# A change to a kernel

A Trainium2 kernel in Tile for eight cores. Each change is traced through the code before it is run; then its result is given, and at the end why.

## The inputs

From the reference program:

~~~python
D_MODEL = 1024
BATCH = 1
SEQ = 256
DEPTH = 2
EXPAND = 2
MIX_W = EXPAND * D_MODEL
A_W = MIX_W // 2
B_W = MIX_W - A_W
POOL_WINDOWS = (2, 4, 8, 16)
POOL_GROUPS = len(POOL_WINDOWS)
POOL_CH = A_W // POOL_GROUPS
CONV_K = 31
IN0_W = A_W + 2 * B_W + MIX_W
HEAD_DIM = 64
N_HEADS = D_MODEL // HEAD_DIM
ATT_W = N_HEADS * HEAD_DIM
IN1_W = 4 * ATT_W
MOBA_BLOCK = 256
MOBA_TOPK = 3
Q_CHUNK = 32
N_EVEN = (DEPTH + 1) // 2
N_ODD = DEPTH // 2
EPS = 1e-6
kernel_name = "hybrid_pool_conformer_moba_block"
_drawn_inputs = setup_float32
def setup_float32(seed: int = 0) -> dict:
    key = jax.random.key(0)
    ks = jax.random.split(key, 20)
    f32 = jnp.float32
    nrm = lambda k, shape, scale: jax.random.normal(k, shape, f32) * scale
    return {
        "x": nrm(ks[0], (BATCH, SEQ, D_MODEL), 1.0),
        "norm0_g": 1.0 + nrm(ks[1], (N_EVEN, D_MODEL), 0.05),
        "w_in0": nrm(ks[2], (N_EVEN, D_MODEL, IN0_W), D_MODEL ** -0.5),
        "pool_w": nrm(ks[3], (N_EVEN, POOL_GROUPS, POOL_CH, POOL_CH), POOL_CH ** -0.5),
        "pool_scale": 1.0 + nrm(ks[4], (N_EVEN, A_W), 0.1),
        "conv_w": nrm(ks[5], (N_EVEN, CONV_K, B_W), CONV_K ** -0.5),
        "conv_b": nrm(ks[6], (N_EVEN, B_W), 0.02),
        "cnorm_g": 1.0 + nrm(ks[7], (N_EVEN, B_W), 0.05),
        "cnorm_b": nrm(ks[8], (N_EVEN, B_W), 0.02),
        "w_out0": nrm(ks[9], (N_EVEN, MIX_W, D_MODEL), 0.5 * MIX_W ** -0.5),
        "norm1_g": 1.0 + nrm(ks[10], (N_ODD, D_MODEL), 0.05),
        "w_in1": nrm(ks[11], (N_ODD, D_MODEL, IN1_W), D_MODEL ** -0.5),
        "q_norm_g": 1.0 + nrm(ks[12], (N_ODD, HEAD_DIM), 0.05),
        "k_norm_g": 1.0 + nrm(ks[13], (N_ODD, HEAD_DIM), 0.05),
        "w_out1": nrm(ks[14], (N_ODD, ATT_W, D_MODEL), 0.5 * ATT_W ** -0.5),
    }
def setup_float32(seed=0):
    import zlib
    import numpy as np
    out = dict(_drawn_inputs(seed))
    spreads = {}
    factors = {'norm0_g': 3.293,
     'pool_scale': 3.115,
     'conv_b': 8.0,
     'cnorm_g': 7.703,
     'cnorm_b': 8.0,
     'norm1_g': 6.1,
     'q_norm_g': 8.0,
     'k_norm_g': 8.0}
    for name, (base, spread) in spreads.items():
        noise = np.random.default_rng([zlib.crc32(name.encode()), seed]).standard_normal(out[name].shape)
        drawn = base * np.exp(spread * noise) if base else spread * noise
        out[name] = __import__('jax').numpy.asarray(drawn.astype(out[name].dtype))
    for name, factor in factors.items():
        out[name] = (out[name] * factor).astype(out[name].dtype)
    return out
def setup_inputs():
    return {k: jnp.asarray(v).astype(jnp.bfloat16) for k, v in setup_float32(0).items()}
~~~

## The kernel

This version passes the check below.

~~~python
import numpy as np
import ml_dtypes
from concourse import mybir
import concourse.bass as bass
F16 = mybir.dt.float16
BF = mybir.dt.bfloat16
F32 = mybir.dt.float32
ALU = mybir.AluOpType
ACT = mybir.ActivationFunctionType
AX = mybir.AxisListType
CORES = ("core_a", "core_b", "hbm")
EPS = 1e-6
SC = 16.0
NEG = -1e30
def input_shard_spec():
    return {
        "pool_w": (None, ("core_a", "core_b"), None, "hbm"),
        "pool_scale": (None, CORES),
        "conv_w": (None, None, CORES),
        "conv_b": (None, CORES),
        "cnorm_g": (None, CORES),
        "cnorm_b": (None, CORES),
        "w_out0": (None, None, CORES),
        "norm1_g": (None, CORES),
        "w_out1": (None, None, CORES),
    }
def _constants():
    bf = ml_dtypes.bfloat16
    pool = np.zeros((4, 256, 256), np.float32)
    for g, w in enumerate((2, 4, 8, 16)):
        for t in range(256):
            lo = max(t + 1 - w, 0)
            pool[g, lo:t + 1, t] += 1.0 / (t + 1 - lo)
            pool[g, t, t] -= 1.0
    slopes = np.exp2(-8.0 * np.arange(1, 17, dtype=np.float32) / 16).astype(np.float32)
    ab = slopes[:, None] * np.arange(256, dtype=np.float32)[None, :]
    hi = ab.astype(bf)
    mid = (ab - hi.astype(np.float32)).astype(bf)
    lo_ = (ab - hi.astype(np.float32) - mid.astype(np.float32)).astype(bf)
    row = np.stack([hi, mid, lo_], 0).reshape(3, 8, 512).transpose(1, 0, 2).copy()
    return pool.astype(np.float16), row
def kernel(tc, ins, outs):
    nc = tc.nc
    out = outs[0]
    pool_np, row_np = _constants()
    pm_d = nc.inline_tensor(pool_np, name="cst_pm")
    row_d = nc.inline_tensor(row_np, name="cst_row")
    V, A, P, G, S = nc.vector, nc.scalar, nc.tensor, nc.gpsimd, nc.sync
    with tc.sbuf_pool(name="sb", bufs=1) as sb, tc.psum_pool(name="ps", bufs=7) as pp, \
            tc.psum_pool(name="pw", bufs=1) as pwp:
        def T(shape, dt, name):
            return sb.tile(shape, dt, name=name)
        def PS(shape, dt=F32):
            return pp.tile(shape, dt, name="psum", tag="psum")
        stall = T([128, 8, 4], F32, "stall")
        s1all = T([128, 8, 2], F32, "s1all")
        ya_all = [T([128, 8, 128], F16, f"ya_all{n}") for n in range(2)]
        yb_all = [T([128, 8, 128], F16, f"yb_all{n}") for n in range(2)]
        h1 = [T([128, 8, 128], F16, f"h1_{n}") for n in range(2)]
        y1all = [T([128, 8, 128], F16, f"y1all{n}") for n in range(2)]
        oall = [T([128 if n == 0 else 64, 8, 128], BF, f"oall{n}") for n in range(3)]
        bufs = [stall, s1all] + ya_all + yb_all + h1 + y1all + oall
        with tc.collective(replica_groups=[list(range(8))], shared_outs=[b[:] for b in bufs], sems=len(bufs)) as cc, \
                tc.manual_schedule():
            sems = list(cc.sems)
            def gather(dst, src, spread=False):
                r = sems.pop()
                if spread:
                    inc = cc.remote_dma_broadcast_einops(dst[:], src, remote_sem=r, repeat="R (a k) f -> S (R a) k f", sizes={"k": 8})
                else:
                    inc = cc.remote_dma_broadcast_einops(dst[:], src, remote_sem=r, repeat="R p f -> S p R f")
                cc.wait_inc(r, inc, acquire=[dst[:]])
            hs = [slice(0, 128), slice(128, 256)]
            c1 = [slice(0, 1), slice(1, 2)]
            xt = T([128, 2, 1024], BF, "xt")
            xr = ins["x"][0].rearrange("(n p) d -> p n d", p=128)
            S.dma_start(out=xt[:, :, 0:512], in_=xr[:, :, 0:512])
            pid = S.partition_id()
            rows_a = T([8, 128], BF, "rows_a")
            A.dma_start(out=rows_a[:], in_=ins["norm0_g"][0].rearrange("(k p) -> k p", p=128))
            A.dma_start(out=xt[:, :, 512:1024], in_=xr[:, :, 512:1024])
            rows_b = T([31, 128], BF, "rows_b")
            A.dma_start(out=rows_b[:], in_=ins["conv_w"][0])
            A.preload_act_table_set("silu_and_others")
            wrm = T([128, 256], BF, "wrm")
            V.memset(wrm[:], 0.0)
            pdum = pwp.tile([128, 256], F32, name="pdum")
            def warm(n):
                for _ in range(n):
                    P.matmul(pdum[:], lhsT=wrm[:, 0:128], rhs=wrm[:], start=True, stop=True, skip_group_check=True)
            idf = T([128, 128], F32, "idf")
            G.memset(idf[:], 1.0)
            G.affine_select(out=idf[:], in_=idf[:], pattern=[[-1, 128]], compare_op=ALU.is_equal, fill=0.0, base=0, channel_multiplier=1)
            idb = T([128, 128], BF, "idb")
            V.tensor_copy(idb[:], idf[:])
            zi = T([128, 164], F16, "zi")
            V.memset(zi[:], 0.0)
            idh = zi[:, 30:158]
            V.tensor_copy(idh, idf[:])
            id4 = T([128, 32], BF, "id4")
            for q in range(4):
                sl = slice(q * 32, q * 32 + 32)
                V.tensor_copy(id4[sl, :], idf[sl, sl])
            nhalf = T([128, 2], F32, "nhalf")
            V.memset(nhalf[:], -0.5)
            onesf = T([128, 1], F32, "onesf")
            V.memset(onesf[:], 1.0)
            ones3 = T([128, 128], BF, "ones3")
            V.memset(ones3[:], 1.0)
            onesh = T([128, 128], F16, "onesh")
            V.memset(onesh[:], 1.0)
            win = ins["w_in0"][0].rearrange("(k p) (c n) -> p k c n", p=128, c=5)
            wb = T([128, 8, 2, 128], BF, "wb")
            for lo in (0, 4):
                for c in (1, 0):
                    S.dma_start(out=wb[:, lo:lo + 4, c], in_=win[:, lo:lo + 4, 1 + c, bass.ds(pid * 128, 128)])
            wa = T([128, 8, 256], BF, "wa")
            for lo in (0, 4):
                S.dma_start(out=wa[:, lo:lo + 4], in_=win[:, lo:lo + 4, 0, bass.ds((pid // 2) * 256, 256)])
            wz = T([128, 2, 8, 128], BF, "wz")
            pw = T([128, 2, 128], BF, "pw")
            pm = T([128, 2, 256], F16, "pm")
            for j in range(2):
                for lo in (0, 4):
                    S.dma_start(out=wz[:, j, lo:lo + 4], in_=win[:, lo:lo + 4, 3 + j, bass.ds(pid * 128, 128)])
                if j == 0:
                    S.dma_start(out=pw[:], in_=ins["pool_w"][0, 0].rearrange("(p j) e -> p j e", j=2))
                    S.dma_start(out=pm[:], in_=pm_d[bass.ds(pid // 2, 1)].rearrange("o (j p) t -> p (o j) t", p=128))
            wo0 = T([128, 2, 8, 128], BF, "wo0")
            win1 = ins["w_in1"][0].rearrange("(k p) (c n) -> p k c n", p=128, c=4)
            w1 = T([128, 4, 8, 128], BF, "w1")
            wo1 = T([128, 8, 128], BF, "wo1")
            alr = T([128, 512], BF, "alr")
            G.memset(alr[:], 0.0)
            def load_wo0(j):
                S.dma_start(out=wo0[:, j], in_=ins["w_out0"][0, j * 1024:(j + 1) * 1024].rearrange("(p k) d -> p k d", k=8))
            def load_w1(c, lo, n=4, gate=True):
                if gate is True:
                    V.memset(w1[0:1, c, lo, 0:1], 0.0)
                elif gate is not False:
                    V.tensor_copy(w1[0:1, c, lo, 0:1], gate)
                S.dma_start(out=w1[:, c, lo:lo + n], in_=win1[:, lo:lo + n, c, bass.ds(pid * 128, 128)])
            load_wo0(1)
            S.dma_start(out=alr[0:3, :], in_=row_d[bass.ds(pid, 1)].rearrange("o r k -> r (o k)"))
            load_w1(0, 0, 4, False)
            rows_d = T([1, 128], BF, "rows_d")
            G.dma_start(out=rows_d[:], in_=ins["conv_b"][:, :])
            rows_c = T([6, 128], BF, "rows_c")
            for j, nm_ in enumerate(["cnorm_g", "cnorm_b", "pool_scale", "norm1_g"]):
                G.dma_start(out=rows_c[j:j + 1, :], in_=ins[nm_][:, :])
            for j, nm_ in enumerate(["q_norm_g", "k_norm_g"]):
                G.dma_start(out=rows_c[4 + j:5 + j, :].rearrange("o (h d) -> o h d", h=2), in_=ins[nm_][:, :].unsqueeze(1).to_broadcast([1, 2, 64]))
            warm(11)
            pss = PS([128, 8], BF)
            P.transpose(pss[:], rows_a[:], idb[0:8, 0:8])
            g0 = T([128, 8], F32, "g0")
            V.tensor_scalar(out=g0[:], in0=pss[:], scalar1=1.0 / SC, scalar2=None, op0=ALU.mult)
            ssq = T([128, 2, 2], F32, "ssq")
            junk = T([128, 4, 512], BF, "junk")
            hT = T([128, 8, 256], F16, "hT")
            pst = []
            psw = None
            def evict(k):
                V.tensor_scalar(out=hT[:, k], in0=pst[k // 2][:, k % 2], scalar1=g0[:, k:k + 1], scalar2=None, op0=ALU.mult)
            for d in range(2):
                for k in range(4 * d, 4 * d + 4):
                    if k % 2 == 0:
                        pst.append(PS([128, 2, 256], BF))
                    for n in range(2):
                        P.transpose(pst[k // 2][:, k % 2, hs[n]], xt[:, n, k * 128:(k + 1) * 128], idb[:])
                if d == 0:
                    psw = PS([128, 33])
                    for b in range(4):
                        for q in range(4):
                            P.matmul(psw[32 * q:32 * q + 32, 8 * b:8 * b + 8], lhsT=rows_b[:, 32 * b:32 * b + 32], rhs=idb[0:31, q:q + 29:4], start=True, stop=True, skip_group_check=True)
                for n in range(2):
                    A.activation(junk[:, 2 * d + n], xt[:, n, d * 512:(d + 1) * 512], ACT.Square, scale=1.0 / 256, accum_out=ssq[:, d, n:n + 1])
            P.matmul(psw[:, 32:33], lhsT=rows_d[:], rhs=ones3[0:1, 0:1], start=True, stop=True, skip_group_check=True)
            for k in range(6):
                evict(k)
            ms = T([128, 2], F32, "ms")
            V.scalar_tensor_tensor(out=ms[:], in0=ssq[:, 0], scalar=4 * EPS / (SC * SC), in1=ssq[:, 1], op0=ALU.add, op1=ALU.add)
            evict(6)
            evict(7)
            r0h = T([128, 2], F32, "r0h")
            G.tensor_tensor(out=r0h[:], in0=ms[:], in1=nhalf[:], op=ALU.pow)
            pidg = G.partition_id()
            xc = T([128, 2, 128], BF, "xc")
            G.tensor_copy(xc[:], xt[:, :, bass.ds(pidg * 128, 128)])
            mkq = T([128, 4, 128], BF, "mkq")
            G.memset(mkq[:], 0.0)
            G.affine_select(out=mkq[:, 2:4], in_=mkq[:, 2:4], pattern=[[0, 2], [1, 128]], compare_op=ALU.is_ge, fill=NEG, base=0, channel_multiplier=-1)
            mqk = T([128, 2, 2, 128], BF, "mqk")
            G.memset(mqk[:], 0.0)
            G.affine_select(out=mqk[:, :, 1], in_=mqk[:, :, 1], pattern=[[0, 2], [-1, 128]], compare_op=ALU.is_ge, fill=NEG, base=0, channel_multiplier=1)
            w4 = T([128, 8, 4], BF, "w4")
            cbias = T([128, 1], F32, "cbias")
            V.tensor_copy(w4[:].rearrange("p i b -> p b i"), psw[:, 0:32].rearrange("p (b i) -> p b i", b=4))
            V.tensor_copy(cbias[:], psw[:, 32:33])
            dg = T([128, 32, 32], BF, "dg")
            def diag(lo, hi):
                V.tensor_tensor(out=dg[:, lo:hi], in0=id4[:].unsqueeze(1).to_broadcast([128, hi - lo, 32]), in1=w4[:].rearrange("p i b -> p (i b)")[:, lo:hi].unsqueeze(2).to_broadcast([128, hi - lo, 32]), op=ALU.mult)
            pbb = [PS([128, 2, 128]) for n in range(2)]
            for k in range(4):
                for n in range(2):
                    P.matmul(pbb[n][:], lhsT=hT[:, k, hs[n]], rhs=wb[:, k], start=(k == 0), stop=False, skip_group_check=True)
            for c in (1, 0):
                for k in range(4, 8):
                    for n in range(2):
                        P.matmul(pbb[n][:, c], lhsT=hT[:, k, hs[n]], rhs=wb[:, k, c], start=False, stop=(k == 7), skip_group_check=True)
            pu = [PS([128, 284]) for b in range(4)]
            diag(0, 32)
            th = T([128, 2, 128], F32, "th")
            uT = T([128, 2, 128], F16, "uT")
            zir = T([128, 2, 164], F16, "zir")
            for n in range(2):
                A.activation(th[:, n], pbb[n][:, 1], ACT.Tanh, scale=r0h[:, c1[n]])
                V.tensor_scalar(out=zir[:, n], in0=zi[:], scalar1=r0h[:, c1[n]], scalar2=None, op0=ALU.mult)
            for n in range(2):
                V.scalar_tensor_tensor(out=uT[:, n], in0=th[:, n], scalar=1.0, in1=pbb[n][:, 0], op0=ALU.add, op1=ALU.mult)
            psa = []
            def aproj(j, lo, hi):
                if lo == 0:
                    psa.append(PS([128, 256]))
                for k in range(lo, hi):
                    P.matmul(psa[j][:], lhsT=wa[:, k, j::2], rhs=hT[:, k], start=(k == 0), stop=(k == 7))
            aproj(0, 0, 4)
            for n in range(2):
                P.matmul(pdum[:, hs[n]], lhsT=onesh[:], rhs=zir[:, n, 30:158], start=True, stop=True, skip_group_check=True)
            aproj(1, 0, 2)
            u4 = T([128, 4, 284], F16, "u4")
            for b in range(4):
                for n in range(2):
                    for q in range(4):
                        sl = slice(q, 158) if n == 0 else slice(30, 156 + q)
                        lo = 0 if n == 0 else 158 - q
                        P.matmul(pu[b][32 * q:32 * q + 32, lo:lo + sl.stop - sl.start], lhsT=uT[:, n, 32 * b:32 * b + 32], rhs=zir[:, n, sl], start=True, stop=True, skip_group_check=True)
                if b % 2 == 0:
                    V.tensor_copy(u4[:, b], pu[b][:, 0:284])
                else:
                    A.copy(u4[:, b], pu[b][:, 0:284])
            aproj(0, 4, 7)
            a16 = T([128, 2, 256], F16, "a16")
            rb = T([128, 256], F32, "rb")
            A.activation(rb[:], pdum[:], ACT.Copy, scale=2.0)
            pc = [PS([128, 128]) for n in range(2)]
            for n in range(2):
                for i in range(8):
                    for b in range(4):
                        P.matmul(pc[n][32 * b:32 * b + 32, :], lhsT=dg[:, 4 * i + b], rhs=u4[:, b, 4 * i + n * 128:4 * i + n * 128 + 128], start=(i == 0), stop=(i == 7), skip_group_check=True)
            c16 = T([128, 2, 128], F16, "c16")
            csq = T([128, 2, 128], BF, "csq")
            for n in range(2):
                V.tensor_scalar(out=c16[:, n], in0=pc[n][:], scalar1=cbias[:], scalar2=None, op0=ALU.add)
            A.activation(csq[:, 0], c16[:, 0], ACT.Square)
            V.tensor_tensor(out=csq[:, 1], in0=c16[:, 1], in1=c16[:, 1], op=ALU.mult)
            idb16 = T([128, 128], BF, "idb16")
            V.tensor_scalar(out=idb16[:], in0=idf[:], scalar1=1.0 / SC, scalar2=None, op0=ALU.mult)
            z = T([128, 2, 256], F32, "z")
            sz = T([128, 2, 256], F32, "sz")
            tot = T([128, 2, 2], F32, "tot")
            qv = T([128, 1, 2], F32, "qv")
            vv = T([128, 2], F32, "vv")
            mean = T([128, 2], F32, "mean")
            rs = T([128, 2], F32, "rs")
            ln = T([128, 2, 128], F16, "ln")
            yb = T([128, 2, 128], F32, "yb")
            y = T([128, 2, 256], F16, "y")
            b16 = T([128, 2, 128], F16, "b16")
            psz = {}
            def zproj(j, lo, hi):
                if lo == 0:
                    psz[j] = PS([128, 256])
                for k in range(lo, hi):
                    P.matmul(psz[j][:], lhsT=wz[:, j, k], rhs=hT[:, k], start=(k == 0), stop=(k == 7))
            def zact(j, n=None):
                cols = slice(0, 256) if n is None else hs[n]
                V.tensor_tensor(out=z[:, j, cols], in0=psz[0][:] if n is None else psz1[n][:], in1=rb[:, cols], op=ALU.mult)
                A.activation(sz[:, j, cols], z[:, j, cols], ACT.Silu)
            st = T([128, 4], F32, "st")
            pst4 = PS([128, 4])
            def stat(n):
                P.matmul(pst4[:, n:n + 1], lhsT=c16[:, n], rhs=onesh[:, 0:1], start=True, stop=True, skip_group_check=True)
            def statq(n):
                P.matmul(pst4[:, 2 + n:3 + n], lhsT=csq[:, n], rhs=ones3[:, 0:1], start=True, stop=True, skip_group_check=True)
            aproj(0, 7, 8)
            aproj(1, 2, 4)
            A.copy(a16[:, 0], psa[0][:])
            stat(0)
            statq(0)
            stat(1)
            aproj(1, 4, 5)
            statq(1)
            V.tensor_copy(st[:], pst4[:])
            gather(stall, st[:])
            V.memset(wo0[0:1, 0, 0, 0:1], 0.0)
            load_wo0(0)
            load_w1(0, 4)
            load_w1(1, 0)
            load_w1(1, 4, 2)
            aproj(1, 5, 8)
            psv = PS([128, 6], BF)
            P.transpose(psv[:], rows_c[:], idb[0:6, 0:6])
            vec = T([128, 6], F32, "vec")
            V.tensor_copy(vec[:], psv[:])
            cng, cnb, psc, g1, qkg = (T([128, 1], F32, nm) for nm in ("cng", "cnb", "psc", "g1", "qkg"))
            V.tensor_scalar(out=cng[:], in0=vec[:, 0:1], scalar1=32.0, scalar2=None, op0=ALU.mult)
            V.tensor_copy(cnb[:], vec[:, 1:2])
            A.copy(a16[:, 1], psa[1][:])
            zproj(0, 0, 4)
            psb = [PS([128, 128]) for n in range(2)]
            for n in range(2):
                for j in range(2):
                    P.matmul(psb[n][:], lhsT=a16[:, j, hs[n]], rhs=pw[:, j], start=(j == 0), stop=(j == 1))
                A.activation(b16[:, n], psb[n][:], ACT.Copy, scale=r0h[:, c1[n]])
            zproj(0, 4, 8)
            V.tensor_reduce(out=tot[:].rearrange("p a b -> p (a b)"), in_=stall[:].rearrange("p r f -> p f r"), axis=AX.X, op=ALU.add)
            V.scalar_tensor_tensor(out=qv[:, 0], in0=tot[:, 0], scalar=-1.0 / 1024, in1=tot[:, 0], op0=ALU.mult, op1=ALU.mult)
            V.tensor_tensor(out=vv[:], in0=qv[:, 0], in1=tot[:, 1], op=ALU.add)
            V.tensor_scalar(out=vv[:], in0=vv[:], scalar1=0.0, scalar2=1024 * EPS, op0=ALU.max, op1=ALU.add)
            G.tensor_tensor(out=rs[:], in0=vv[:], in1=nhalf[:], op=ALU.pow)
            V.tensor_scalar(out=mean[:], in0=tot[:, 0], scalar1=1.0 / 1024, scalar2=None, op0=ALU.mult)
            V.tensor_scalar(out=psc[:], in0=vec[:, 2:3], scalar1=2.0 / SC, scalar2=None, op0=ALU.mult)
            V.tensor_copy(g1[:], vec[:, 3:4])
            V.scalar_tensor_tensor(out=qkg[:], in0=vec[:, 4:5], scalar=0.125, in1=vec[:, 5:6], op0=ALU.mult, op1=ALU.mult)
            pcT = PS([128, 2, 128], F16)
            for n in range(2):
                P.transpose(pcT[:, n], c16[:, n], idh)
            zact(0)
            psz1 = [PS([128, 128]) for n in range(2)]
            def zproj1(n, lo, hi):
                for k in range(lo, hi):
                    P.matmul(psz1[n][:], lhsT=wz[:, 1, k], rhs=hT[:, k, hs[n]], start=(k == 0), stop=(k == 7), skip_group_check=True)
            zproj1(0, 0, 4)
            psy = PS([128, 256])
            for n in range(2):
                P.matmul(psy[:], lhsT=b16[:, n], rhs=pm[:, n], start=(n == 0), stop=(n == 1))
            zproj1(0, 4, 8)
            zproj1(1, 0, 2)
            def yaout(n):
                V.scalar_tensor_tensor(out=y[:, 0, hs[n]], in0=psy[:, hs[n]], scalar=psc[:], in1=sz[:, 0, hs[n]], op0=ALU.mult, op1=ALU.mult)
                gather(ya_all[n], y[:, 0, hs[n]], True)
            def ybout(n):
                V.scalar_tensor_tensor(out=y[:, 1, hs[n]], in0=yb[:, n], scalar=1.0 / SC, in1=sz[:, 1, hs[n]], op0=ALU.mult, op1=ALU.mult)
                gather(yb_all[n], y[:, 1, hs[n]], True)
            def lnorm(n):
                V.tensor_scalar(out=ln[:, n], in0=pcT[:, n], scalar1=mean[:, c1[n]], scalar2=rs[:, c1[n]], op0=ALU.subtract, op1=ALU.mult)
            def lntr(n):
                P.transpose(ptn[:, n], ln[:, n], idh)
            def lnact(n):
                A.activation(yb[:, n], ptn[:, n], ACT.Silu, scale=cng[:], bias=cnb[:])
            t1 = T([128, 2], F32, "t1")
            et1 = T([128, 2], F32, "et1")
            lt = T([128, 2], F32, "lt")
            r1 = T([128, 2], F32, "r1")
            qsq = T([128, 2, 256], F32, "qsq")
            qm = T([128, 2, 4], F32, "qm")
            qr = T([128, 2, 4], F32, "qr")
            qk16 = T([128, 2, 2, 128], F16, "qk16")
            ex = T([128, 2, 128], F32, "ex")
            zr = T([128, 2, 128], F32, "zr")
            sz1 = T([128, 2, 128], F32, "sz1")
            kT = T([128, 256], F16, "kT")
            nm = T([128, 2, 2], BF, "nm")
            rl = T([128, 2, 2], F32, "rl")
            y1 = T([128, 2, 128], F16, "y1")
            y1T = T([128, 2, 128], F16, "y1T")
            o16 = T([128, 2, 128], BF, "o16")
            pT = [T([128, n + 1, 2, 128], F16, f"pT{n}") for n in range(2)]
            ptt, pvt = {}, []
            pse0 = []
            pq, pz, pv, pt, pS, pe, po, pf = ({} for _ in range(8))
            def qkproj(n, lo=0, hi=8):
                if lo == 0:
                    pq[n] = PS([128, 2, 128])
                for k in range(lo, hi):
                    P.matmul(pq[n][:], lhsT=h1[n][:, k], rhs=w1[:, 0:2, k], start=(k == 0), stop=(k == 7))
            def proj1(n, d, c, lo=0, hi=8):
                if d is pz:
                    d[n] = pdum[:, hs[n]]
                elif lo == 0:
                    if n == 0:
                        pvt.append(PS([128, 2, 128]))
                    d[n] = pvt[0][:, n]
                for k in range(lo, hi):
                    P.matmul(d[n], lhsT=h1[n][:, k], rhs=w1[:, c, k], start=(k == 0 and (n == 0 or d is pz)), stop=(k == 7), skip_group_check=True)
            def n_sq(n):
                A.activation(qsq[:, n], pq[n][:].rearrange("p a b -> p (a b)"), ACT.Square)
            def n_red(n):
                V.tensor_reduce(out=qm[:, n], in_=qsq[:, n].rearrange("p (a d) -> p a d", d=64), axis=AX.X, op=ALU.add)
            def n_ln(n):
                A.activation(qm[:, n], qm[:, n], ACT.Ln, scale=1.0 / 64, bias=et1[:, c1[n]])
            def n_exp(n):
                A.activation(qr[:, n], qm[:, n], ACT.Exp, scale=-0.5)
            def n_mul(n):
                V.tensor_tensor(
                    out=qk16[:, n].rearrange("p c (h d) -> p (c h) d", d=64),
                    in0=pq[n][:].rearrange("p c (h d) -> p (c h) d", d=64),
                    in1=qr[:, n].unsqueeze(2).to_broadcast([128, 4, 64]), op=ALU.mult)
            def qktr_pe(n):
                if n == 0:
                    ptt[1] = PS([128, 2, 128], F16)
                ptt[0, n] = PS([128, 128], F16)
                P.transpose(ptt[1][:, n], qk16[:, n, 1], idh)
                P.transpose(ptt[0, n][:], qk16[:, n, 0], idh)
            def qktr_kev(n):
                A.copy(kT[:, hs[n]], ptt[1][:, n])
            def qktr_qev(n):
                for h in range(2):
                    sl = slice(h * 64, h * 64 + 64)
                    V.tensor_scalar(out=qT[sl, n, h], in0=ptt[0, n][sl, :], scalar1=qkg[sl], scalar2=None, op0=ALU.mult)
            def s_pre(n):
                w = 128 * (n + 1)
                if n == 0:
                    pse0.append(PS([128, 2, 2, 128]))
                pS[n] = pse0[0][:, 0] if n == 0 else PS([128, 2, w])[:]
                P.matmul(pS[n], lhsT=idb[:], rhs=mqk[:, :, 1 - n:2].rearrange("p h a b -> p h (a b)"), start=True, stop=False, skip_group_check=True)
                P.matmul(pS[n], lhsT=ones3[:], rhs=alr[:].rearrange("r (h k) -> r h k", h=2)[:, :, 0:w], start=False, stop=False, skip_group_check=True)
            def s_mm(n):
                for h in range(2):
                    P.matmul(pS[n][:, h], lhsT=qT[:, n, h], rhs=kT[:, 0:128 * (n + 1)], start=False, stop=(h == 1), skip_group_check=True)
            def s_max(n):
                V.tensor_reduce(out=nm[:, n], in_=pS[n], axis=AX.X, op=ALU.max, negate=True)
            def e_pre(n):
                pe[n] = pse0[0][:, 1:2] if n == 0 else PS([128, n + 1, 2, 128])[:]
                P.matmul(pe[n].rearrange("p j h q -> p (j h) q"), lhsT=idb[:], rhs=mkq[:, 2 - 2 * n:4], start=(n == 1), stop=False, skip_group_check=True)
                for j in range(n + 1):
                    for h in range(2):
                        P.matmul(pe[n][:, j, h], lhsT=alr[:, h * 256 + j * 128:h * 256 + (j + 1) * 128], rhs=ones3[:], start=False, stop=False, skip_group_check=True)
            def e_mm(n):
                for j in range(n + 1):
                    P.matmul(pe[n][:, j], lhsT=kT[:, hs[j]], rhs=qT[:, n], start=False, stop=False, skip_group_check=True)
            def e_max_pe(n):
                for j in range(n + 1):
                    for h in range(2):
                        P.matmul(pe[n][:, j, h], lhsT=nm[:, n, h:h + 1].to_broadcast([128, 128]), rhs=idb[:], start=False, stop=True, skip_group_check=True)
            def e_exp(n):
                A.activation(pT[n][:], pe[n], ACT.Exp)
            def vcopy(n):
                V.tensor_scalar(out=v16[:, n, :, 0:64], in0=pv[n].rearrange("p (h d) -> p h d", d=64), scalar1=r1[:, c1[n]], scalar2=None, op0=ALU.mult)
            def zrelu(n):
                A.activation(zr[:, n], pz[n], ACT.Relu, scale=r1[:, c1[n]], bias=c40[:, 0:1])
            def zsig1():
                A.activation(ex[:], zr[:], ACT.Exp, scale=-1.0, bias=c40[:, 0:1])
                G.tensor_scalar(out=zr[:], in0=zr[:], scalar1=-40.0, scalar2=None, op0=ALU.add)
            def zsig2():
                A.activation(ex[:], ex[:], ACT.Ln, bias=1.0)
            def zsig3():
                A.activation(ex[:], ex[:], ACT.Exp, scale=-1.0, bias=c40[:, 1:2])
            def zmul():
                V.tensor_tensor(out=sz1[:], in0=zr[:], in1=ex[:], op=ALU.mult)
            def pvmm(n):
                po[n] = PS([128, 2, 65])
                for h in range(2):
                    for j in range(n + 1):
                        P.matmul(po[n][:, h], lhsT=pT[n][:, j, h], rhs=v16[:, j, h], start=(j == 0), stop=(j == n))
            def y1rec(n):
                V.reciprocal(rl[:, n].unsqueeze(2), po[n][:, :, 64:65])
            def y1out(n, h):
                V.scalar_tensor_tensor(out=y1[:, n, h * 64:(h + 1) * 64], in0=po[n][:, h, 0:64], scalar=rl[:, n, h:h + 1], in1=sz1[:, n, h * 64:(h + 1) * 64], op0=ALU.mult, op1=ALU.mult)
            def y1send(n):
                py = PS([128, 128], F16)
                P.transpose(py[:], y1[:, n], idh)
                if n == 0:
                    A.copy(y1T[:, n], py[:])
                else:
                    V.tensor_copy(y1T[:, n], py[:])
                gather(y1all[n], y1T[:, n], True)
            def out_pre(n):
                pf[n] = PS([128, 128])
                P.matmul(pf[n][:], lhsT=x1[:, hs[n]], rhs=idf[:], start=True, stop=False)
            def outproj(n):
                for k in range(8):
                    P.matmul(pf[n][:], lhsT=y1all[n][:, k], rhs=wo1[:, k], start=False, stop=(k == 7))
                V.tensor_scalar(out=o16[:, n], in0=pf[n][:], scalar1=SC, scalar2=None, op0=ALU.mult)
                if n == 0:
                    gather(oall[0], o16[:, 0])
                    S.dma_start(out=out[0, 0:128, :], in_=oall[0][:].rearrange("p r c -> p (r c)"))
                else:
                    for a in range(2):
                        gather(oall[1 + a], o16[a * 64:a * 64 + 64, 1])
                    for a in range(2):
                        (A, S)[a].dma_start(out=out[0, 128 + a * 64:192 + a * 64, :], in_=oall[1 + a][:].rearrange("p r c -> p (r c)"))
            x1 = T([128, 256], F32, "x1")
            x1sq = T([128, 256], BF, "x1sq")
            h1c = T([128, 256], F16, "h1c")
            s1 = T([128, 2], F32, "s1")
            ptn = PS([128, 2, 128], F16)
            lnorm(0)
            lntr(0)
            zproj1(1, 2, 8)
            lnact(0)
            yaout(0)
            zact(1, 0)
            lnorm(1)
            lntr(1)
            s_pre(1)
            e_pre(1)
            ps1 = [PS([128, 128])]
            P.matmul(ps1[0][:], lhsT=xc[:, 0], rhs=idb16[:], start=True, stop=False, skip_group_check=True)
            lnact(1)
            ybout(0)
            zact(1, 1)
            yaout(1)
            ybout(1)
            load_w1(1, 6, 2)
            ps1.append(PS([128, 128]))
            P.matmul(ps1[1][:], lhsT=xc[:, 1], rhs=idb16[:], start=True, stop=False, skip_group_check=True)
            A.preload_act_table_set("natural_log_exp_and_others")
            v16 = T([128, 2, 2, 65], F16, "v16")
            V.memset(v16[:, :, :, 64:65], 1.0)
            qT = T([128, 2, 2, 128], F16, "qT")
            V.memset(qT[:], 0.0)
            c40 = T([128, 2], F32, "c40")
            V.memset(c40[:, 0:1], 40.0)
            V.memset(c40[:, 1:2], -float(np.log(SC)))
            for n in range(2):
                p = ps1[n]
                for k in range(8):
                    P.matmul(p[:], lhsT=wo0[:, 0, k], rhs=ya_all[n][:, k], start=False, stop=False, skip_group_check=True)
                if n == 0:
                    warm(1)
                for k in range(8):
                    P.matmul(p[:], lhsT=wo0[:, 1, k], rhs=yb_all[n][:, k], start=False, stop=(k == 7), skip_group_check=True)
                V.tensor_scalar(out=h1c[:, hs[n]], in0=p[:], scalar1=g1[:], scalar2=None, op0=ALU.mult)
                gather(h1[n], h1c[:, hs[n]])
                A.activation(x1sq[:, hs[n]], p[:], ACT.Square)
                if n == 0:
                    load_w1(3, 0)
            s_pre(0)
            warm(2)
            qkproj(0, 0, 3)
            ps2 = PS([128, 2])
            for n in range(2):
                P.matmul(ps2[:, c1[n]], lhsT=x1sq[:, hs[n]], rhs=ones3[:, 0:1], start=True, stop=True)
            load_w1(3, 4, gate=x1sq[0:1, 255:256])
            load_w1(2, 0)
            load_w1(2, 4)
            V.memset(wo1[0:1, 0, 0:1], 0.0)
            S.dma_start(out=wo1[:], in_=ins["w_out1"][0].rearrange("(p k) d -> p k d", k=8))
            V.tensor_copy(s1[:], ps2[:])
            gather(s1all, s1[:])
            for n in range(2):
                V.tensor_copy(x1[:, hs[n]], ps1[n][:])
            V.tensor_reduce(out=t1[:], in_=s1all[:].rearrange("p r f -> p f r"), axis=AX.X, op=ALU.add)
            V.tensor_scalar(out=et1[:], in0=t1[:], scalar1=EPS / 1024, scalar2=EPS * EPS / (SC * SC), op0=ALU.mult, op1=ALU.add)
            V.tensor_scalar(out=t1[:], in0=t1[:], scalar1=1.0 / 1024, scalar2=EPS / (SC * SC), op0=ALU.mult, op1=ALU.add)
            qkproj(0, 3, 8)
            n_sq(0)
            n_red(0)
            qkproj(1)
            n_ln(0)
            n_exp(0)
            n_sq(1)
            n_mul(0)
            n_red(1)
            e_pre(0)
            proj1(0, pz, 3, 0, 4)
            qktr_pe(0)
            n_ln(1)
            qktr_qev(0)
            qktr_kev(0)
            n_exp(1)
            A.activation(lt[:], t1[:], ACT.Ln)
            proj1(0, pz, 3, 4, 8)
            proj1(1, pz, 3)
            n_mul(1)
            A.activation(r1[:], lt[:], ACT.Exp, scale=-0.5)
            s_mm(0)
            e_mm(0)
            zrelu(0)
            qktr_pe(1)
            qktr_kev(1)
            qktr_qev(1)
            s_max(0)
            zrelu(1)
            zsig1()
            proj1(0, pv, 2)
            s_mm(1)
            e_mm(1)
            s_max(1)
            e_max_pe(0)
            proj1(1, pv, 2)
            zsig2()
            e_exp(0)
            zsig3()
            e_max_pe(1)
            out_pre(0)
            e_exp(1)
            vcopy(0)
            vcopy(1)
            pvmm(0)
            y1rec(0)
            zmul()
            y1out(0, 0)
            pvmm(1)
            y1out(0, 1)
            y1send(0)
            y1rec(1)
            y1out(1, 0)
            y1out(1, 1)
            out_pre(1)
            y1send(1)
            warm(7)
            outproj(0)
            warm(1)
            outproj(1)
~~~

## The check

Each version is built for the chip and then run in the instruction-level simulator with its race detector on. The run must end, and the outputs must be finite and agree with the reference within bounds. A version can fail by a data race, a semaphore race, a deadlock, NaN or inf, wrong values, a read of memory that it has not written, or a refusal by the build. The simulator fills memory that was never written with NaN and refuses most reads of bytes that still belong to an earlier tile. Tile gives a tile its slot at its first write; tiles of one tag take their slots in the order in which the code first writes them, while other ready work may be reordered; a deadlock over slots is found when the kernel is built.

## Change 1, to the kernel above

~~~diff
--- before.py
+++ after.py
@@ -53,7 +53,7 @@
         def PS(shape, dt=F32):
             return pp.tile(shape, dt, name="psum", tag="psum")
         stall = T([128, 8, 4], F32, "stall")
-        s1all = T([128, 8, 2], F32, "s1all")
+        s1all = T([16, 256], BF, "s1all")
         ya_all = [T([128, 8, 128], F16, f"ya_all{n}") for n in range(2)]
         yb_all = [T([128, 8, 128], F16, f"yb_all{n}") for n in range(2)]
         h1 = [T([128, 8, 128], F16, f"h1_{n}") for n in range(2)]
@@ -63,9 +63,11 @@
         with tc.collective(replica_groups=[list(range(8))], shared_outs=[b[:] for b in bufs], sems=len(bufs)) as cc, \
                 tc.manual_schedule():
             sems = list(cc.sems)
-            def gather(dst, src, spread=False):
+            def gather(dst, src, spread=False, rows=False):
                 r = sems.pop()
-                if spread:
+                if rows:
+                    inc = cc.remote_dma_broadcast_einops(dst[:], src, remote_sem=r, repeat="R p f -> S (R p) f")
+                elif spread:
                     inc = cc.remote_dma_broadcast_einops(dst[:], src, remote_sem=r, repeat="R (a k) f -> S (R a) k f", sizes={"k": 8})
                 else:
                     inc = cc.remote_dma_broadcast_einops(dst[:], src, remote_sem=r, repeat="R p f -> S p R f")
@@ -109,6 +111,12 @@
             V.memset(ones3[:], 1.0)
             onesh = T([128, 128], F16, "onesh")
             V.memset(onesh[:], 1.0)
+            blk = T([128, 128], BF, "blk")
+            V.memset(blk[:], 0.0)
+            for h in range(2):
+                V.memset(blk[h * 64:h * 64 + 64, h * 64:h * 64 + 64], 1.0)
+            nlo = T([2, 1], F32, "nlo")
+            V.tensor_scalar(out=nlo[:], in0=idf[0:2, 1:2], scalar1=-1.0, scalar2=None, op0=ALU.mult)
             win = ins["w_in0"][0].rearrange("(k p) (c n) -> p k c n", p=128, c=5)
             wb = T([128, 8, 2, 128], BF, "wb")
             for lo in (0, 4):
@@ -349,14 +357,11 @@
                 P.transpose(ptn[:, n], ln[:, n], idh)
             def lnact(n):
                 A.activation(yb[:, n], ptn[:, n], ACT.Silu, scale=cng[:], bias=cnb[:])
-            t1 = T([128, 2], F32, "t1")
-            et1 = T([128, 2], F32, "et1")
             lt = T([128, 2], F32, "lt")
             r1 = T([128, 2], F32, "r1")
-            qsq = T([128, 2, 256], F32, "qsq")
-            qm = T([128, 2, 4], F32, "qm")
-            qr = T([128, 2, 4], F32, "qr")
-            qk16 = T([128, 2, 2, 128], F16, "qk16")
+            qsq = T([128, 2, 2, 128], BF, "qsq")
+            ql = T([128, 2, 2, 128], F32, "ql")
+            qr = T([128, 2, 2, 128], F32, "qr")
             ex = T([128, 2, 128], F32, "ex")
             zr = T([128, 2, 128], F32, "zr")
             sz1 = T([128, 2, 128], F32, "sz1")
@@ -367,14 +372,15 @@
             y1T = T([128, 2, 128], F16, "y1T")
             o16 = T([128, 2, 128], BF, "o16")
             pT = [T([128, n + 1, 2, 128], F16, f"pT{n}") for n in range(2)]
-            ptt, pvt = {}, []
+            pvt, pn = [], {}
             pse0 = []
             pq, pz, pv, pt, pS, pe, po, pf = ({} for _ in range(8))
             def qkproj(n, lo=0, hi=8):
                 if lo == 0:
                     pq[n] = PS([128, 2, 128])
                 for k in range(lo, hi):
-                    P.matmul(pq[n][:], lhsT=h1[n][:, k], rhs=w1[:, 0:2, k], start=(k == 0), stop=(k == 7))
+                    for c in range(2):
+                        P.matmul(pq[n][:, c], lhsT=w1[:, c, k], rhs=h1[n][:, k], start=(k == 0 and c == 0), stop=(k == 7), skip_group_check=True)
             def proj1(n, d, c, lo=0, hi=8):
                 if d is pz:
                     d[n] = pdum[:, hs[n]]
@@ -385,30 +391,24 @@
                 for k in range(lo, hi):
                     P.matmul(d[n], lhsT=h1[n][:, k], rhs=w1[:, c, k], start=(k == 0 and (n == 0 or d is pz)), stop=(k == 7), skip_group_check=True)
             def n_sq(n):
-                A.activation(qsq[:, n], pq[n][:].rearrange("p a b -> p (a b)"), ACT.Square)
-            def n_red(n):
-                V.tensor_reduce(out=qm[:, n], in_=qsq[:, n].rearrange("p (a d) -> p a d", d=64), axis=AX.X, op=ALU.add)
+                A.activation(qsq[:, n], pq[n][:], ACT.Square)
+            def n_eps(n):
+                pn[n] = PS([128, 2, 128])
+                P.matmul(pn[n][:], lhsT=ones3[0:16, :], rhs=s1all[:, hs[n]].unsqueeze(1).to_broadcast([16, 2, 128]), start=True, stop=False, skip_group_check=True)
+            def n_sum(n):
+                P.matmul(pn[n][:], lhsT=blk[:], rhs=qsq[:, n], start=False, stop=True, skip_group_check=True)
             def n_ln(n):
-                A.activation(qm[:, n], qm[:, n], ACT.Ln, scale=1.0 / 64, bias=et1[:, c1[n]])
+                A.activation(ql[:, n], pn[n][:], ACT.Ln, scale=1.0 / 64, bias=c40[:, 3:4])
             def n_exp(n):
-                A.activation(qr[:, n], qm[:, n], ACT.Exp, scale=-0.5)
+                A.activation(qr[:, n], ql[:, n], ACT.Exp, scale=-0.5)
             def n_mul(n):
-                V.tensor_tensor(
-                    out=qk16[:, n].rearrange("p c (h d) -> p (c h) d", d=64),
-                    in0=pq[n][:].rearrange("p c (h d) -> p (c h) d", d=64),
-                    in1=qr[:, n].unsqueeze(2).to_broadcast([128, 4, 64]), op=ALU.mult)
-            def qktr_pe(n):
-                if n == 0:
-                    ptt[1] = PS([128, 2, 128], F16)
-                ptt[0, n] = PS([128, 128], F16)
-                P.transpose(ptt[1][:, n], qk16[:, n, 1], idh)
-                P.transpose(ptt[0, n][:], qk16[:, n, 0], idh)
-            def qktr_kev(n):
-                A.copy(kT[:, hs[n]], ptt[1][:, n])
-            def qktr_qev(n):
-                for h in range(2):
-                    sl = slice(h * 64, h * 64 + 64)
-                    V.tensor_scalar(out=qT[sl, n, h], in0=ptt[0, n][sl, :], scalar1=qkg[sl], scalar2=None, op0=ALU.mult)
+                V.scalar_tensor_tensor(out=qT[:, n], in0=pq[n][:, 0], scalar=qkg[:], in1=qr[:, n, 0], op0=ALU.mult, op1=ALU.mult)
+                V.tensor_tensor(out=kT[:, hs[n]], in0=pq[n][:, 1], in1=qr[:, n, 1], op=ALU.mult)
+            def rowr():
+                for n in range(2):
+                    P.matmul(pdum[:, c1[n]], lhsT=s1all[:, hs[n]], rhs=ones3[0:16, 0:1], start=True, stop=True, skip_group_check=True)
+                A.activation(lt[:], pdum[:, 0:2], ACT.Ln, scale=1.0 / (64 * EPS), bias=c40[:, 2:3])
+                A.activation(r1[:], lt[:], ACT.Exp, scale=-0.5)
             def s_pre(n):
                 w = 128 * (n + 1)
                 if n == 0:
@@ -418,7 +418,7 @@
                 P.matmul(pS[n], lhsT=ones3[:], rhs=alr[:].rearrange("r (h k) -> r h k", h=2)[:, :, 0:w], start=False, stop=False, skip_group_check=True)
             def s_mm(n):
                 for h in range(2):
-                    P.matmul(pS[n][:, h], lhsT=qT[:, n, h], rhs=kT[:, 0:128 * (n + 1)], start=False, stop=(h == 1), skip_group_check=True)
+                    P.matmul(pS[n][:, h], lhsT=qT[h * 64:h * 64 + 64, n], rhs=kT[h * 64:h * 64 + 64, 0:128 * (n + 1)], start=False, stop=(h == 1), skip_group_check=True)
             def s_max(n):
                 V.tensor_reduce(out=nm[:, n], in_=pS[n], axis=AX.X, op=ALU.max, negate=True)
             def e_pre(n):
@@ -429,7 +429,8 @@
                         P.matmul(pe[n][:, j, h], lhsT=alr[:, h * 256 + j * 128:h * 256 + (j + 1) * 128], rhs=ones3[:], start=False, stop=False, skip_group_check=True)
             def e_mm(n):
                 for j in range(n + 1):
-                    P.matmul(pe[n][:, j], lhsT=kT[:, hs[j]], rhs=qT[:, n], start=False, stop=False, skip_group_check=True)
+                    for h in range(2):
+                        P.matmul(pe[n][:, j, h], lhsT=kT[h * 64:h * 64 + 64, hs[j]], rhs=qT[h * 64:h * 64 + 64, n], start=False, stop=False, skip_group_check=True)
             def e_max_pe(n):
                 for j in range(n + 1):
                     for h in range(2):
@@ -484,7 +485,8 @@
             x1 = T([128, 256], F32, "x1")
             x1sq = T([128, 256], BF, "x1sq")
             h1c = T([128, 256], F16, "h1c")
-            s1 = T([128, 2], F32, "s1")
+            s1 = T([2, 256], BF, "s1")
+            s1h = T([2, 256], BF, "s1h")
             ptn = PS([128, 2, 128], F16)
             lnorm(0)
             lntr(0)
@@ -509,11 +511,12 @@
             A.preload_act_table_set("natural_log_exp_and_others")
             v16 = T([128, 2, 2, 65], F16, "v16")
             V.memset(v16[:, :, :, 64:65], 1.0)
-            qT = T([128, 2, 2, 128], F16, "qT")
-            V.memset(qT[:], 0.0)
-            c40 = T([128, 2], F32, "c40")
+            qT = T([128, 2, 128], F16, "qT")
+            c40 = T([128, 4], F32, "c40")
             V.memset(c40[:, 0:1], 40.0)
             V.memset(c40[:, 1:2], -float(np.log(SC)))
+            V.memset(c40[:, 2:3], EPS / (SC * SC))
+            V.memset(c40[:, 3:4], EPS * EPS / (SC * SC))
             for n in range(2):
                 p = ps1[n]
                 for k in range(8):
@@ -524,74 +527,67 @@
                     P.matmul(p[:], lhsT=wo0[:, 1, k], rhs=yb_all[n][:, k], start=False, stop=(k == 7), skip_group_check=True)
                 V.tensor_scalar(out=h1c[:, hs[n]], in0=p[:], scalar1=g1[:], scalar2=None, op0=ALU.mult)
                 gather(h1[n], h1c[:, hs[n]])
-                A.activation(x1sq[:, hs[n]], p[:], ACT.Square)
+                A.activation(x1sq[:, hs[n]], p[:], ACT.Square, scale=float(np.sqrt(64 * EPS / 1024)))
                 if n == 0:
                     load_w1(3, 0)
             s_pre(0)
             warm(2)
             qkproj(0, 0, 3)
-            ps2 = PS([128, 2])
-            for n in range(2):
-                P.matmul(ps2[:, c1[n]], lhsT=x1sq[:, hs[n]], rhs=ones3[:, 0:1], start=True, stop=True)
+            ps2 = PS([2, 256])
+            for n in range(2):
+                P.matmul(ps2[:, hs[n]], lhsT=ones3[:, 0:2], rhs=x1sq[:, hs[n]], start=True, stop=True)
             load_w1(3, 4, gate=x1sq[0:1, 255:256])
             load_w1(2, 0)
             load_w1(2, 4)
             V.memset(wo1[0:1, 0, 0:1], 0.0)
             S.dma_start(out=wo1[:], in_=ins["w_out1"][0].rearrange("(p k) d -> p k d", k=8))
-            V.tensor_copy(s1[:], ps2[:])
-            gather(s1all, s1[:])
+            V.tensor_copy(s1h[:], ps2[:])
+            V.scalar_tensor_tensor(out=s1[:], in0=s1h[:], scalar=nlo[:], in1=ps2[:], op0=ALU.mult, op1=ALU.add)
+            gather(s1all, s1[:], rows=True)
             for n in range(2):
                 V.tensor_copy(x1[:, hs[n]], ps1[n][:])
-            V.tensor_reduce(out=t1[:], in_=s1all[:].rearrange("p r f -> p f r"), axis=AX.X, op=ALU.add)
-            V.tensor_scalar(out=et1[:], in0=t1[:], scalar1=EPS / 1024, scalar2=EPS * EPS / (SC * SC), op0=ALU.mult, op1=ALU.add)
-            V.tensor_scalar(out=t1[:], in0=t1[:], scalar1=1.0 / 1024, scalar2=EPS / (SC * SC), op0=ALU.mult, op1=ALU.add)
             qkproj(0, 3, 8)
             n_sq(0)
-            n_red(0)
-            qkproj(1)
+            qkproj(1, 0, 3)
+            n_eps(0)
+            n_sum(0)
             n_ln(0)
+            rowr()
+            qkproj(1, 3, 8)
             n_exp(0)
             n_sq(1)
+            n_eps(1)
+            n_sum(1)
             n_mul(0)
-            n_red(1)
+            n_ln(1)
             e_pre(0)
-            proj1(0, pz, 3, 0, 4)
-            qktr_pe(0)
-            n_ln(1)
-            qktr_qev(0)
-            qktr_kev(0)
             n_exp(1)
-            A.activation(lt[:], t1[:], ACT.Ln)
-            proj1(0, pz, 3, 4, 8)
-            proj1(1, pz, 3)
-            n_mul(1)
-            A.activation(r1[:], lt[:], ACT.Exp, scale=-0.5)
+            proj1(0, pz, 3)
             s_mm(0)
             e_mm(0)
+            s_max(0)
+            n_mul(1)
+            proj1(1, pz, 3)
             zrelu(0)
-            qktr_pe(1)
-            qktr_kev(1)
-            qktr_qev(1)
-            s_max(0)
             zrelu(1)
-            zsig1()
-            proj1(0, pv, 2)
             s_mm(1)
             e_mm(1)
             s_max(1)
             e_max_pe(0)
+            zsig1()
+            proj1(0, pv, 2)
+            e_exp(0)
+            zsig2()
+            e_max_pe(1)
             proj1(1, pv, 2)
-            zsig2()
-            e_exp(0)
             zsig3()
-            e_max_pe(1)
             out_pre(0)
             e_exp(1)
             vcopy(0)
             vcopy(1)
+            zmul()
             pvmm(0)
             y1rec(0)
-            zmul()
             y1out(0, 0)
             pvmm(1)
             y1out(0, 1)
~~~

### Trace

1. The hunks, in order.
- `s1all` becomes `[16, 256]` BF; it remains in `bufs`.
- `gather` gains `rows=True` with the pattern `"R p f -> S (R p) f"`.
- New constants: `blk` (two 64x64 blocks of ones) and `nlo` `[2, 1]`.
- `t1`, `et1`, `qm`, `qk16` and `ptt` go; `qsq` is BF, `ql` and `qr` are `[128, 2, 2, 128]`, and `pn` is a dict of PSUM tiles.
- `qkproj` swaps operands, giving channels on partitions.
- `n_eps`, `n_sum` and `rowr` are new; `n_mul` writes `qT` and `kT` directly; the `qktr_*` helpers go.
- `s_mm` and `e_mm` contract over 64 partitions per head.
- `s1` and `s1h` are `[2, 256]` BF; `qT` is `[128, 2, 128]`; `c40` has four columns.
- `x1sq` is scaled, `ps2` is `[2, 256]`, and the final calls are reordered.

2. The gather. `s1` is 2 rows by 256; eight senders times 2 rows is 16, matching `s1all`. The `bufs` list still has 11 entries, so `sems=len(bufs)` and the pop count per gather are unchanged. `wait_inc(r, inc, acquire=[dst[:]])` still precedes the readers `n_eps` and `rowr`. Closed.

3. Does the hi/lo split hold? `nlo` is `-idf[0:2, 1:2]`, that is 0 on partition 0 and -1 on partition 1. Both rows of `ps2` hold the column sum, because `lhsT=ones3[:, 0:2]`. `s1h` is the rounded sum; `s1` row 0 becomes the sum and row 1 the sum minus its rounded value. Adding the 16 rows restores the total. In the `scalar_tensor_tensor`, only `in1=ps2[:]` is in PSUM, which the Trainium skill's PSUM page allows (one PSUM tensor input). `s1h`, `nlo` and `s1` all start at partition 0.

4. Scaling. `x1sq` carries 64*EPS/1024 times the square. `n_ln` multiplies by 1/64 and adds `c40[:,3:4]` = EPS²/SC²: the old `et1`. `rowr` multiplies by 1/(64*EPS) and adds `c40[:,2:3]` = EPS/SC²: the old `t1`. All four `c40` columns get a memset before these reads. The values agree with the old path.

5. `qkproj` indices. `h1[n][:, k]` is 128 channels by 128 tokens and `w1[:, c, k]` is 128 channels by 128 outputs, so `pq[n][:, c]` is outputs by tokens. At k=0, c=0 `start=True` clears the bank's bits; at k=0, c=1 the bits are clear, so that write overwrites; from k=1 to k=7 both add. The split calls 0..3 and 3..8 keep the same tile. Correct.

6. Normalisation. `n_eps(n)` starts the bank with K=16 over both `c` columns, and `n_sum(n)` adds `blk` times `qsq[:, n]`, the sum within each head's 64 partitions. Partition p of `blk` reaches only its own head. `n_mul` applies `qkg[:]` per channel to `qT` and leaves `kT` plain, matching the old product. `qT` and `kT` are fully written for each `n` before that `n` is read, so the removed `V.memset(qT[:], 0.0)` leaves no unwritten byte.

7. PSUM slots (7). At `ps2`, live tiles are `pS[1]`, `pe[1]`, `ps1[0]`, `ps1[1]`, `pse0`, `pq[0]` and `ps2`: seven. `pq[1]`, `pn[0]` and `pn[1]` can take the slots of `ps2` and the two `ps1` tiles. Those are freed by `s1` and the `x1` copies, which depend on nothing later on the PE queue. `pvt`, `po`, `pf` and `py` come after `pn` and `pq` are released. No cycle appears.

8. `pdum`. `rowr` writes columns 0 and 1, then the scalar engine reads them into `lt`; `proj1(0, pz, 3)` starts over columns 0..127 afterwards and Tile orders that write behind the read. `proj1(1, pz, 3)` clears bits only after group 0 is complete. Closed.

9. The heads. The new `s_mm` line is `lhsT=qT[h * 64:h * 64 + 64, n], rhs=kT[h * 64:h * 64 + 64, 0:128 * (n + 1)]`, output `pS[n][:, h]`. For n=0, h=0 the operands start at partition 0 with K=64; for h=1 they start at partition 64. The outputs are columns 0..127 and 128..255 of `pS[0]`, inside one bank of `pse0`, on all 128 partitions. For n=1 the outputs are columns 0..255 and 256..511 of one full bank.

10. Can these two matmuls run together, and does anything order them? The Trainium skill's TensorE page takes the row tile from where the operands start in SBUF, and has matmuls in distinct row groups run concurrently, a few nanoseconds apart. The PSUM page says different row tiles may not access one bank at the same time, that software must keep them apart, and that at four or more fp32 columns the collision error is raised. Here there are 128 or 256 columns. Both instructions sit on the PE queue. Tile gives two TensorE instructions queue order only and names this very case, row tiles into one bank, as its exception. No line lies between h=0 and h=1, and the disjoint columns do not help, since the conflict is by bank and quadrant.

11. Did the old version have this? The old `s_mm` used `qT[:, n, h]` with all 128 partitions and zeros in the other head, so each matmul occupied every row. The removed `memset` of `qT` carried that padding. Its small-K matmuls in one bank (`rows_b` K=31, `rows_d` K=1 into `psw`) all start at partition 0, one row tile. The hazard is new.

12. The remaining places. `e_mm` repeats it: for each `j`, h=0 and h=1 write `pe[n][:, j, h]` of one bank from partitions 0..63 and 64..127; for n=1 this is four matmuls alternating row tiles. In `n_eps`/`n_sum`, K=16 shares its rows with the K=128 matmul that follows, so those are not disjoint row tiles.

13. Weighing. Arithmetic, gather, slots and writers hold. The first fault expected is in `s_mm(0)`: two unordered writes from row tiles 0 and 64 into the bank of `pse0`, on every schedule since the lines are adjacent. The forecast is a PSUM bank conflict; the doubt left is whether the detector covers a pair on the one PE queue.

Verdict before the run: it fails with a data race (chance of passing: 27 in 100).

### Result

The version failed with a data race.

~~~text
concourse.bass_interp.WorkerRaceCondition: Worker process crashed during simulation: 1 (exit code 1), 2 (exit code 1), 3 (exit code 1), 4 (exit code 1), 6 (exit code 1), 7 (exit code 1), 8 (exit code 1)
Worker 1 raised bass_rust.PsumBankConflict: PSUM bank conflict (core 0): PE WRITE(psum_664) and the earlier PE WRITE(psum_664) both use PSUM bank 5, partitions 0-31, and nothing orders them: the earlier instruction is PE instruction #640 and engine PE is only synchronized with PE instructions through #612. PSUM collision: two Tensor Engine matmuls from different row tiles (stationary operands at SBUF partitions 0 and 64, tiling mode 64x128) write the same PSUM bank quadrant (partitions 0-127 and 0-127) without ordering. The PE array runs different row tiles of one tiling mode concurrently; on  [cut]
Prior Instruction I-749 :  PE Matmult wait:S[DVE_88]>=83 out=[dt.float32@psum_664_set:[[512, 128], [1, 128]]] in=[dt.float16@kT_555_set:[[256, 64], [1, 128]], dt.float16@qT_615_set:[[256, 64], [1, 128]]] start_tensor_calc=False stop_tensor_calc=False tile_size=(64, 128) tile_position=(0, 0) ldweights=False  layer=timed_kernel
Current Instruction I-750 :  PE Matmult out=[dt.float32@psum_664_set+128:[[512, 128], [1, 128]]] in=[dt.float16@kT_555_set+16384:[[256, 64], [1, 128]], dt.float16@qT_615_set+16384:[[256, 64], [1, 128]]] start_tensor_calc=False stop_tensor_calc=True tile_size=(64, 128) tile_position=(64, 0) ldweights=False  layer=timed_kernel
Prior Instruction Traceback:
File "kernel.py", line 566, in kernel
s_mm(0)
File "kernel.py", line 421, in s_mm
P.matmul(pS[n][:, h], lhsT=qT[h * 64:h * 64 + 64, n], rhs=kT[h * 64:h * 64 + 64, 0:128 * (n + 1)], start=False, stop=(h == 1), skip_group_check=True)
~~~

## Trying a fix

Steps 10 and 12 found this fault. I-749 and I-750 are the h=0 and h=1 matmuls of `s_mm(0)`, tile positions (0, 0) and (64, 0), both writing `psum_664` in bank 5. `e_mm` needs the same cure: 128-row operands, with zeros in `qT` for the other head.

~~~diff
--- before.py
+++ after.py
@@ -403,5 +403,7 @@
                 A.activation(qr[:, n], ql[:, n], ACT.Exp, scale=-0.5)
             def n_mul(n):
-                V.scalar_tensor_tensor(out=qT[:, n], in0=pq[n][:, 0], scalar=qkg[:], in1=qr[:, n, 0], op0=ALU.mult, op1=ALU.mult)
+                for h in range(2):
+                    sl = slice(h * 64, h * 64 + 64)
+                    V.scalar_tensor_tensor(out=qT[sl, n, h], in0=pq[n][sl, 0], scalar=qkg[sl], in1=qr[sl, n, 0], op0=ALU.mult, op1=ALU.mult)
                 V.tensor_tensor(out=kT[:, hs[n]], in0=pq[n][:, 1], in1=qr[:, n, 1], op=ALU.mult)
             def rowr():
@@ -419,5 +421,5 @@
             def s_mm(n):
                 for h in range(2):
-                    P.matmul(pS[n][:, h], lhsT=qT[h * 64:h * 64 + 64, n], rhs=kT[h * 64:h * 64 + 64, 0:128 * (n + 1)], start=False, stop=(h == 1), skip_group_check=True)
+                    P.matmul(pS[n][:, h], lhsT=qT[:, n, h], rhs=kT[:, 0:128 * (n + 1)], start=False, stop=(h == 1), skip_group_check=True)
             def s_max(n):
                 V.tensor_reduce(out=nm[:, n], in_=pS[n], axis=AX.X, op=ALU.max, negate=True)
@@ -430,6 +432,5 @@
             def e_mm(n):
                 for j in range(n + 1):
-                    for h in range(2):
-                        P.matmul(pe[n][:, j, h], lhsT=kT[h * 64:h * 64 + 64, hs[j]], rhs=qT[h * 64:h * 64 + 64, n], start=False, stop=False, skip_group_check=True)
+                    P.matmul(pe[n][:, j], lhsT=kT[:, hs[j]], rhs=qT[:, n], start=False, stop=False, skip_group_check=True)
             def e_max_pe(n):
                 for j in range(n + 1):
@@ -512,5 +513,6 @@
             v16 = T([128, 2, 2, 65], F16, "v16")
             V.memset(v16[:, :, :, 64:65], 1.0)
-            qT = T([128, 2, 128], F16, "qT")
+            qT = T([128, 2, 2, 128], F16, "qT")
+            V.memset(qT[:], 0.0)
             c40 = T([128, 4], F32, "c40")
             V.memset(c40[:, 0:1], 40.0)
~~~

Every score matmul now spans all 128 rows, so no pair runs in different row tiles, and the zero half removes the other head's channels. `n_mul` still writes `qT` straight from `pq` and `qr`, with each half's inputs in one start quadrant. PSUM tiles and their order stay the same; `qT` grows by 512 bytes per partition. The remaining risk is a fault after `s_mm(0)`, or wrong values from the BF sums, which the first run never reached. Chance of passing: 88 in 100.

The patched version passed the check.

The run confirms that the patched version passes; it was not run on a chip. The patch cures the fault in `s_mm` and `e_mm`, though no run tested the `e_mm` hunk alone. It gives up the 64-partition contraction and the dropped zero fill of `qT`. The forecast's "which the first run never reached" is false if it is read of the BF sums themselves: both `n_sum` calls stand before `s_mm(0)` on the PE queue. What the first run did not reach is the rest of the kernel after the fault and the output comparison.

## Why change 1 failed

The deciding rule is on the Trainium skill's PSUM page: different row tiles may not write one bank at the same time, and software must order them. Queue order does not. Before the change, the zeros in `qT` let each head's matmul span all 128 rows, so there were no separate row tiles. The hazard is real on trn2. This kernel on a chip: not run.

The trace in hindsight. The forecast was right. Steps 9 to 11 decided it: start partitions 0 and 64, one bank, queue order only.

Step 2 is false in "11 entries": `bufs` holds 13, and the gathers pop 13 semaphores, so its conclusion that the counts match stands.

Step 7's count of seven is right, though it does not say why `ptn` and `psz1[1]` are gone. They are read for the last time in `lnact(1)` and `zact(1, 1)`, which feed `yb_all[1]`, and the matmuls that read `yb_all[1]` stand before `ps2` on the PE queue. The patched version keeps the same PSUM tiles and builds, which supports the step's conclusion.

Step 12's `e_mm` fault is likely, but no run reported it; the patched version lacks it. Its `n_eps` and `n_sum` pair stays in the patched version.

The doubt whether the detector covers a pair on the one PE queue is settled: it does.

To carry over. When a change cuts a matmul's contraction to partition slices with different starts, check whether matmuls from different row tiles write one PSUM bank quadrant unordered, adjacent in the code or not; disjoint columns and a shared PE queue do not order them.
